# A change to a kernel

A Trainium2 kernel in raw Bass. Each change is traced through the code before it is run; then its result is given, and at the end why.

## The inputs

From the reference program:

~~~python
D_MODEL = 1024
BATCH = 1
SEQ = 512
DEPTH = 1
DEC_BATCH = 1
DEC_SEQ = 32
PAST_LEN = 256
CHUNK = 64
N_META = 16
ROPE_THETA = 500000.0
EPS = 1e-6
QBLOCK = 128
A_HEADS = 8
A_NOPE = 64
A_ROPE = 32
A_V = 64
A_QRANK = 256
A_KVRANK = 128
A_SCALE = (A_NOPE + A_ROPE) ** -0.5
B_HEADS = 8
B_HEAD_DIM = 64
B_ROT = B_HEAD_DIM // 4
B_SCALE = B_HEAD_DIM ** -0.5
IDX_HEADS = 8
IDX_DIM = 64
IDX_ROT = IDX_DIM // 4
IDX_TOPK = 256
IDX_W_SCALE = (IDX_HEADS * IDX_DIM) ** -0.5
PEER_HEADS = 8
PEER_DKEY = 128
N_KEYS = 128
N_EXPERTS = N_KEYS * N_KEYS
PEER_TOPK = 16
PEER_BLOCK = 256
IN_SPLITS = (A_QRANK, A_KVRANK, A_ROPE, B_HEADS * B_HEAD_DIM, B_HEAD_DIM, B_HEAD_DIM,
             IDX_HEADS * IDX_DIM, IDX_HEADS, IDX_DIM, D_MODEL, D_MODEL)
IN_COLS = A_QRANK + A_KVRANK + A_ROPE + B_HEADS * B_HEAD_DIM + 2 * B_HEAD_DIM + IDX_HEADS * IDX_DIM + IDX_HEADS + IDX_DIM + 2 * D_MODEL
kernel_name = 'hybrid_mla_dsa_peer_stream_step'
~~~

The reference program's inputs, by name, type and shape:

~~~text
x_prompt: float32 [1, 512, 1024]
x_sample: float32 [1, 32, 1024]
cache_a_latent: float32 [1, 1, 256, 128]
cache_a_kpe: float32 [1, 1, 256, 32]
cache_b_k: float32 [1, 1, 256, 64]
cache_b_v: float32 [1, 1, 256, 64]
cache_b_idx_k: float32 [1, 1, 256, 64]
meta_tokens: float32 [16, 1024]
ln1_g: float32 [1, 1024]
w_in: float32 [1, 1024, 3688]
a_q_norm_g: float32 [1, 256]
a_kv_norm_g: float32 [1, 128]
a_w_uq: float32 [1, 256, 768]
a_w_ukv: float32 [1, 128, 1024]
a_qk_g: float32 [1, 2, 96]
b_qk_g: float32 [1, 2, 64]
w_o_a: float32 [1, 512, 1024]
w_o_b: float32 [1, 512, 1024]
w_out: float32 [1, 1024, 1024]
ln2_g: float32 [1, 1024]
peer_wq: float32 [1, 1024, 1024]
peer_subkeys: float32 [1, 8, 2, 128, 64]
peer_u: float32 [1, 16384, 1024]
peer_v: float32 [1, 16384, 1024]
~~~

## The kernel

This version passes the check below. Parts that the changes do not touch are left out, as marked.

~~~python
import numpy as np
import concourse.bass as bass
from concourse import mybir
F32 = mybir.dt.float32
F32R = mybir.dt.float32r
BF16 = mybir.dt.bfloat16
U32 = mybir.dt.uint32
ALU = mybir.AluOpType
ACT = mybir.ActivationFunctionType
AX_X = mybir.AxisListType.X
P = 128
D = 1024
DC = D // P
SEQ, DEC, META, PAST = 512, 32, 16, 256
TOK = SEQ + DEC + META
NQ = SEQ + DEC
NT = 5
KEYS = META + SEQ + PAST + DEC
KPROMPT = META + SEQ
KCACHE = KPROMPT
KSAMPLE = KPROMPT + PAST
CHUNK = 64
EPS = 1e-6
THETA = 500000.0
H = 8
NOPE, ROPE, AV = 64, 32, 64
AQK = NOPE + ROPE
QRANK, KVRANK = 256, 128
HD = 64
BROT = HD // 4
A_SCALE = AQK ** -0.5
B_SCALE = HD ** -0.5
IDX_SCALE = (H * HD) ** -0.5
TOPK_P = min(256, SEQ // 4)
TOPK_S = min(256, (PAST + DEC) // 4)
C_KV = QRANK
C_KPE = C_KV + KVRANK
C_B = C_KPE + ROPE
NPAIR = H + 1
C_BV = C_B + NPAIR * 2 * HD
C_IW = C_BV + HD
COLS = C_IW + H
PJ = COLS // 4
assert PJ * 4 == COLS and PJ <= 512
NKEY = 128
PH = 8
TOPE = 16
SLOTS = PH * TOPE
HALF = NQ // 2
HIDE = -1e30
NEG = -3.0e38
TAKEN = -3.3e38
SEEN = -3.2e38
GAINS = KVRANK + ROPE + NPAIR * HD + AQK + NOPE
G_KPE = KVRANK
G_B = G_KPE + ROPE
G_Q = G_B + NPAIR * HD
G_KN = G_Q + AQK
TABS = 2 * ROPE + 2 * BROT
def rows_of(t):
    return P if t < 4 else DEC + META
def queries_of(t):
    return P if t < 4 else DEC
def key_columns(t):
    if t < 4:
        return [(0, P, META + P * t)]
    if t == 4:
        return [(0, DEC, KSAMPLE), (DEC, META, 0)]
    return [(0, P, KCACHE + P * (t - 5))]
class Plan:
    def __init__(self, nc, at):
        self.nc, self.at = nc, at
    def __call__(self, name, shape, dt=F32):
        size = int(np.prod(shape[1:])) * (2 if dt == BF16 else 4)
        size = (size + 31) // 32 * 32
        t = self.nc.alloc_sbuf_tensor_at(name, shape, dt, offset=self.at)
        self.at += size
        return t
BASE = 16512
class Chain:
    def __init__(self, eng):
        self.eng, self.n = eng, {}
    def __call__(self, ins, sem):
        ins.then_inc(sem, 1)
        self.n[sem.name] = self.n.get(sem.name, 0) + 1
        self.eng.wait_ge(sem, self.n[sem.name])
def mid(ap, n):
    return ap.unsqueeze(1).to_broadcast([ap.shape[0], n, ap.shape[1]])
def last(ap, n):
    return ap.unsqueeze(2).to_broadcast([ap.shape[0], ap.shape[1], n])
def project(nc, io, m, sem):
# ... lines 92 to 116 left out
    psum = lambda name, shape: nc.psum_tensor(name, shape, F32)
    with psum("ps_x", [P, DC, P]) as ps_x, psum("ps_pj", [P, 2, 512]) as ps_pj, \
            psum("ps_tr", [P, 2, 4, P]) as ps_tr, psum("ps_mm", [P, 2, 512]) as ps_mm, nc.Block() as block:
        s_x = [sem(f"a_x{t}") for t in range(NT)]
        s_win = [sem(f"a_win{c}") for c in range(4)]
# ... lines 122 to 158 left out
        before = {6: 5, 0: 6, 1: 0, 2: 1, 3: 2, 4: 3}
        def pair(buf, g):
            return buf[:, C_B + 2 * HD * g:C_B + 2 * HD * (g + 1)]
        @block.sync
        def _(sp):
            def load_x(t):
                if t < 4:
                    sp.dma_start(x2[t % 2][:, :], io.x_prompt[P * t:P * (t + 1), :]).then_inc(s_x[t], 16)
                else:
                    sp.dma_start(x2[t % 2][0:DEC, :], io.x_sample[:, :]).then_inc(s_x[t], 16)
                    sp.dma_start(x2[t % 2][DEC:DEC + META, :], io.meta_tokens[:, :]).then_inc(s_x[t], 16)
# ... lines 170 to 181 left out
            for t in range(NT):
# ... lines 183 to 186 left out
                buf = pr[t % 2]
                for dst, c0, n in ((0, C_KV, KVRANK), (1, C_KPE, ROPE), (2, C_B + 2 * HD * H, HD),
                                   (3, C_BV, HD), (4, C_B + 2 * HD * H + HD, HD)):
                    if t < 4:
                        sp.dma_start(io.new_p[dst][META + P * t:META + P * (t + 1), :],
                                     buf[:, c0:c0 + n]).then_inc(s_out[t % 2], 16)
                    else:
                        sp.dma_start(io.new_s[dst][:, :], buf[0:DEC, c0:c0 + n]).then_inc(s_out[0], 16)
                        sp.dma_start(io.new_p[dst][0:META, :],
                                     buf[DEC:DEC + META, c0:c0 + n]).then_inc(s_out[0], 16)
            sp.wait_ge(s_out[0], 16 * 5 * 4)
            sp.wait_ge(s_out[1], 16 * 5 * 2)
        @block.gpsimd
        def _(pool):
            nc.gpsimd.memset(ident[:, :], 0.0).then_inc(s_ident, 1)
            pool.wait_ge(s_ident, 1)
            nc.gpsimd.affine_select(out=ident[:, :], in_=ident[:, :], compare_op=ALU.not_equal, fill=1.0,
                                    base=0, pattern=[[-1, P]], channel_multiplier=1).then_inc(s_ident, 1)
        @block.scalar
        def _(act):
            act.dma_start(m.bik[0:HD, KCACHE:KSAMPLE], io.bk_t[:, :]).then_inc(s_cache, 16)
# ... lines 208 to 210 left out
            def root(n_sem, r_sem, n, dst, src):
                act.wait_ge(n_sem, n)
                nc.scalar.activation(dst, src, ACT.Sqrt).then_inc(r_sem, 1)
            def proj_out(t, quarters):
                r = rows_of(t)
                for c in quarters:
                    act.wait_ge(s_proj, 4 * t + c + 1)
                    if c == 0 and t >= 2:
                        act.wait_ge(s_out[t % 2], 16 * 5 * (t // 2))
                        act.wait_ge(s_tr, index[(t - 2, "pair", 2)] + 1)
                    nc.scalar.copy(pr[t % 2][0:r, PJ * c:PJ * (c + 1)],
                                   ps_pj[0:r, c % 2, 0:PJ]).then_inc(s_pr, 1)
            def tr_out(key):
# ... lines 224 to 228 left out
                if kind == "lat":
# ... lines 230 to 233 left out
                    for j in range(2):
                        nc.scalar.activation(cq[:, j, 0:r], bank[:, j, 0:r], ACT.Copy, scale=qg[:, j:j + 1])
                    nc.scalar.copy(lat[:, 0:r], bank[:, 2, 0:r]).then_inc(s_trc, 1)
                    return
                moves = []
                for r0, nr, k0 in key_columns(t):
                    if kind == "pair" and g == 2:
                        moves.append((m.bik[:, k0:k0 + nr], bank[:, 0, r0:r0 + nr]))
                    if kind == "k":
                        moves.append((m.kt[0:AQK, 4 * g:4 * g + 4, k0:k0 + nr], bank[0:AQK, :, r0:r0 + nr]))
                nq = queries_of(t)
                if kind == "pair" and g < 2:
                    moves.append((m.biq[:, 4 * g:4 * g + 4, P * t:P * t + nq], bank[:, :, 0:nq]))
                if kind == "q":
                    moves.append((m.qt[0:AQK, 4 * g:4 * g + 4, P * t:P * t + nq], bank[0:AQK, :, 0:nq]))
                for i, (dst, src) in enumerate(moves):
                    ins = nc.scalar.copy(dst, src)
                ins.then_inc(s_trc, 1)
            def mm_out(t, kind):
                r = rows_of(t) if t < NT else P
                for j in range(2):
                    act.wait_ge(s_mm, mm_index[(t, kind, j)] + 1)
                    if kind == "q":
                        if j == 0 and t:
                            act.wait_ge(s_tr, index[(t - 1, "q", 1)] + 1)
                        nc.scalar.copy(qf[0:r, 4 * j:4 * j + 4, :],
                                       ps_mm[0:r, j, 0:4 * AQK].rearrange("p (h c) -> p h c", h=4)
                                       ).then_inc(s_mmc, 1)
                    else:
                        if j == 0 and t in before:
                            act.wait_ge(s_tr, index[(before[t], "k", 1)] + 1)
                        kv = ps_mm[0:r, j, :].rearrange("p (h c) -> p h c", h=4)
                        nc.scalar.copy(kf[0:r, 4 * j:4 * j + 4, 0:NOPE], kv[:, :, 0:NOPE])
                        nc.scalar.copy(m.va[0:r, t, 4 * j:4 * j + 4, :], kv[:, :, NOPE:]).then_inc(s_mmc, 1)
            def root_latents(t):
                root(s_ms_l, s_rt_l, t + 1, stp[:, 2, 0:2], stp[:, 1, 0:2])
            def root_rows(t):
                lo = 0 if t < NT else 16
                root(s_ms_q, s_rt_q, turn_of[t] + 1, stq[:, 2, lo:24], stq[:, 1, lo:24])
# ... lines 273 to 301 left out
            act.wait_ge(s_cache, 16 * 4)
        @block.vector
        def _(dve):
            step = Chain(dve)
# ... lines 306 to 310 left out
            def x_scale(t):
                r = rows_of(t)
                dve.wait_ge(s_x[t], 16 if t < 4 else 32)
                if t:
                    dve.wait_ge(s_xT, DC * t)
                step(v.tensor_tensor_reduce(out=xs[0:r, :], in0=x2[t % 2][0:r, :], in1=x2[t % 2][0:r, :],
                                            scale=1.0, scalar=0.0, op0=ALU.mult, op1=ALU.add,
                                            accum_out=stx[0:r, 0:1]), s_step)
                v.tensor_scalar(stx[:, 1:2], stx[:, 0:1], 1.0 / D, EPS, ALU.mult, ALU.add).then_inc(s_ms_x, 1)
                dve.wait_ge(s_rt_x, t + 1)
                step(v.reciprocal(stx[:, 3:4], stx[:, 2:3]), s_step)
                step(v.tensor_scalar(xs[0:r, :], x2[t % 2][0:r, :], stx[0:r, 3:4], None, ALU.mult), s_xs)
            def hT_out(t):
                r = rows_of(t)
                for j in range(2):
                    dve.wait_ge(s_xT, DC * t + 4 * (j + 1))
                    v.tensor_tensor(m.ht[:, 4 * j:4 * j + 4, P * t:P * t + r], ps_x[:, 4 * j:4 * j + 4, 0:r],
                                    last(ln1[:, 4 * j:4 * j + 4], r), ALU.mult).then_inc(s_hT, 1)
            def rotate(x, cos, sin, n, half):
                r = x.shape[0]
                a = t1[0:r, 0:2 * n * half].rearrange("p (n k) -> p n k", n=n)
                b = t2[0:r, 0:2 * n * half].rearrange("p (n k) -> p n k", n=n)
                v.tensor_tensor(a, x, mid(cos, n), ALU.mult)
                v.tensor_tensor(b[:, :, 0:half], x[:, :, half:2 * half], mid(sin[:, 0:half], n), ALU.mult)
                step(v.tensor_tensor(b[:, :, half:2 * half], x[:, :, 0:half],
                                     mid(sin[:, half:2 * half], n), ALU.mult), s_step)
                return v.tensor_tensor(x, a, b, ALU.add)
# ... lines 338 to 428 left out
            for t in range(NT):
# ... lines 430 to 434 left out
                if t + 1 < NT:
                    latent_norm(t + 1)
        @block.tensor
        def _(pe):
            def x_transposes(t):
                r = rows_of(t)
                pe.wait_ge(s_xs, t + 1)
                if t:
                    pe.wait_ge(s_hT, 2 * t)
                for c in range(DC):
                    nc.tensor.transpose(ps_x[:, c, 0:r], xs[0:r, P * c:P * (c + 1)],
                                        ident[0:r, 0:r]).then_inc(s_xT, 1)
            def projection(t, quarters=range(4)):
                r = rows_of(t)
                pe.wait_ge(s_hT, 2 * t + 2)
                for c in quarters:
                    if t == 0:
                        pe.wait_ge(s_win[c], 16)
                    if 4 * t + c >= 2:
                        pe.wait_ge(s_pr, 4 * t + c - 1)
                    for k in range(DC):
                        ins = nc.tensor.matmul(ps_pj[0:r, c % 2, 0:PJ], m.ht[:, k, P * t:P * t + r],
                                               w_tok[:, c, k, :], start=(k == 0), stop=(k == DC - 1))
                    ins.then_inc(s_proj, 1)
# ... lines 459 to 518 left out
def attend(nc, io, m, sem):
# ... lines 520 to 539 left out
    N = len(units)
# ... lines 541 to 544 left out
    TURN, VALUES, LAG = 2, 3, 3
# ... lines 546 to 548 left out
    def keys(t):
        return (0, META + P * (t + 1)) if t < 4 else (KPROMPT, PAST + DEC)
    def blocks(t):
        if t < 4:
            return [(META + P * j, P, j) for j in range(t + 1)] + [(0, META, None)]
        return [(0, P, 5), (P, P, 6), (PAST, DEC, 4)]
    def value(kind, h, r, j):
        if kind == "mla":
            return m.va[0:r, j, h, :] if j is not None else vm[0:r, AV * h:AV * (h + 1)]
        return m.vb[0:r, j, :] if j is not None else vm[0:r, H * AV:]
    def halves(buf, t):
        q, nk = queries_of(t), keys(t)[1]
        return buf[0:q, 0:nk].rearrange("p (a k) -> p a k", a=2)
    psum = lambda name, shape: nc.psum_tensor(name, shape, F32)
    with psum("ps_sc", [P, 2, 2, 512]) as ps_sc, psum("ps_pt", [P, 4, P]) as ps_pt, \
            psum("ps_o", [P, 2, 512]) as ps_o, psum("ps_g", [P, 512]) as ps_g, nc.Block() as block:
        s_wg = [sem("b_wg0"), sem("b_wg1")]
        s_gate = sem("b_gate")
# ... lines 567 to 578 left out
        s_o = sem("b_o")
        @block.sync
        def _(sp):
            sp.dma_start(vm[:, 0:H * AV], m.va[DEC:DEC + META, 4, :, :].rearrange("p h c -> p (h c)")).then_inc(s_vm, 16)
            sp.dma_start(vm[:, H * AV:], m.vb[DEC:DEC + META, 4, :]).then_inc(s_vm, 16)
            for i in range(2 * DC):
                if i >= 2:
                    sp.wait_ge(s_gate, 2 * (i - 1))
                sp.dma_start(wg[i % 2][:, :, :], io.w_gate[i, :, :, :]).then_inc(s_wg[i % 2], 16)
        def turned_at(j, r, q):
            return ps_pt[0:r, j, 0:q] if j < 4 else ps_g[0:r, 0:q]
        def wait_consumed(eng, n):
            if n in idx_no:
                eng.wait_ge(s_rel, idx_no[n] + 1)
            else:
                eng.wait_ge(s_logit, att_no[n] + 1)
        @block.tensor
        def _(pe):
            def scores(n):
# ... lines 598 to 612 left out
            def turn(n):
                t, kind, h = units[n]
                q, i = queries_of(t), att_no[n]
                pe.wait_ge(s_prob, i + 1)
                if t == 3 and h == 0:
                    pe.wait_ge(s_gatec, len(gates))
                for j, (c, r, _) in enumerate(blocks(t)):
                    ins = nc.tensor.transpose(turned_at(j, r, q), prob[i % 3][0:q, c:c + r], ident[0:q, 0:q])
                ins.then_inc(s_pt, 1)
            def values(n):
# ... lines 623 to 625 left out
                pe.wait_ge(s_ptc, i + 1)
                if h == 0 and t:
                    pe.wait_ge(s_o, 2 * t - 1 + x)
                if i == 0:
# ... lines 630 to 635 left out
            def gate(g):
                i, hf = gates[g]
                if hf == 0:
                    pe.wait_ge(s_wg[i % 2], 16 * (i // 2 + 1))
                if g:
                    pe.wait_ge(s_gatec, g)
                for k in range(DC):
                    ins = nc.tensor.matmul(ps_g[:, 0:HALF], wg[i % 2][:, k, :], m.ht[:, k, HALF * hf:HALF * (hf + 1)],
                                           start=(k == 0), stop=(k == DC - 1))
                ins.then_inc(s_gate, 1)
            for n in range(N + VALUES):
# ... lines 647 to 652 left out
                if n in gate_at:
                    gate(gate_at[n])
        @block.scalar
        def _(act):
            def unit(n):
# ... lines 658 to 669 left out
                if i >= 3:
                    act.wait_ge(s_pt, i - 2)
                if h == 0 and t >= 2:
                    act.wait_ge(s_o, 2 * (t - 2) + 1 + x)
                nk = keys(t)[1]
                nc.scalar.activation(prob[i % 3][0:q, 0:nk], logit[i % 3][0:q, 0:nk], ACT.Exp,
                                     bias=mx[0:q, i % 3, 1:2], scale=A_SCALE if x == 0 else B_SCALE,
                                     accum_out=total[0:q, t % 2, x, h:h + 1]).then_inc(s_prob, 1)
            def turned(n):
                t, kind, h = units[n]
                q, i = queries_of(t), att_no[n]
                act.wait_ge(s_pt, i + 1)
                if i >= 2:
                    act.wait_ge(s_pv, i - 1)
                bl = blocks(t)
                full = sum(r == P for _, r, _ in bl)
                nc.scalar.copy(probT[i % 2][:, 0:full, 0:q], ps_pt[:, 0:full, 0:q])
                r = bl[-1][1]
                nc.scalar.copy(probT[i % 2][0:r, full, 0:q], turned_at(full, r, q)).then_inc(s_ptc, 1)
            for n in range(N + TURN):
                if n - TURN in att_no:
# ... lines 691 to 693 left out
                if n - 1 in gate_at:
                    g = gate_at[n - 1]
                    i, hf = gates[g]
                    act.wait_ge(s_gate, g + 1)
                    nc.scalar.copy(m.sg[:, i // DC, i % DC, HALF * hf:HALF * (hf + 1)],
                                   ps_g[:, 0:HALF]).then_inc(s_gatec, 1)
        @block.vector
        def _(dve):
            step = Chain(dve)
            v = nc.vector
            def index_unit(n):
                t, _, h = units[n]
                q, nk = queries_of(t), keys(t)[1]
                i = idx_no[n]
                dve.wait_ge(s_rel, i + 1)
                w = m.iw[0:q, t, h:h + 1]
                if h == 0:
                    step(v.tensor_scalar(score[0:q, 0:nk], rel[i % 2][0:q, 0:nk], w, None, ALU.mult), s_acc)
                else:
                    step(v.scalar_tensor_tensor(out=score[0:q, 0:nk], in0=rel[i % 2][0:q, 0:nk], scalar=w,
                                                in1=score[0:q, 0:nk], op0=ALU.mult, op1=ALU.add), s_acc)
            def hide_ahead(t):
                if t < 4:
                    nk = keys(t)[1]
                    step(v.memset(score[0:CHUNK, nk - CHUNK:nk], NEG), s_step)
            def choose_some(t, h):
                q, nk = queries_of(t), keys(t)[1]
                sc = score[0:q, 0:nk]
                rounds = (TOPK_P if t < 4 else TOPK_S) // 8
                assert rounds <= 2 * H
                for _ in range(2 * h, min(2 * h + 2, rounds)):
                    step(v.max(best[0:q, :], sc), s_step)
                    step(v.match_replace(sc, best[0:q, :], sc, TAKEN), s_step)
            def hide_unchosen(t):
                q, nk = queries_of(t), keys(t)[1]
                sc = score[0:q, 0:nk]
                step(v.tensor_scalar(biasB[0:q, 0:nk], sc, SEEN, HIDE, ALU.is_gt, ALU.mult), s_step)
                if t < 4:
                    step(v.tensor_tensor(biasB[0:q, 0:nk], biasB[0:q, 0:nk], biasA[0:q, KPROMPT - nk:], ALU.add),
                         s_step)
            def logits(n):
# ... lines 735 to 746 left out
                step(v.tensor_tensor_reduce(out=halves(logit[i % 3], t), in0=ps_sc[0:q, n % 2, :, 0:nk // 2],
                                            in1=bias, scale=1.0, scalar=NEG, op0=ALU.add, op1=ALU.max,
                                            accum_out=mx[0:q, i % 3, 0:1]), s_logit)
                v.tensor_scalar(mx[0:q, i % 3, 1:2], mx[0:q, i % 3, 0:1],
                                -(A_SCALE if kind == "mla" else B_SCALE), None, ALU.mult).then_inc(s_max, 1)
            def normalise(n):
                t, kind, _ = units[n]
                q, x = queries_of(t), 0 if kind == "mla" else 1
                dve.wait_ge(s_pv, att_no[n] + 1)
                step(v.reciprocal(inv[0:q, :], total[0:q, t % 2, x, :]), s_step)
                step(v.tensor_tensor(m.oab[0:q, t, x, :].rearrange("p (h c) -> p h c", h=H),
                                     ps_o[0:q, x, :].rearrange("p (h c) -> p h c", h=H),
                                     last(inv[0:q, :], AV), ALU.mult), s_o)
            step(v.memset(biasA[:, :], 0.0), s_step)
            step(v.memset(biasA[0:CHUNK, KPROMPT - CHUNK:], HIDE), s_step)
            for n in range(N + LAG):
# ... lines 763 to 774 left out
                k = n - LAG
                if k >= 0 and units[k][1] != "index" and units[k][2] == H - 1:
                    normalise(k)
def merge(nc, io, m, sem):
# ... lines 779 to 794 left out
    assert lo.at <= m.temps
    hrows = m.hrows = Plan(nc, m.temps)("hrows", [P, NT, D])
    m.wq0 = Plan(nc, lo.at)("wq0", [P, DC, P])
    m.after_wq0 = lo.at + DC * P * 4
# ... lines 799 to 801 left out
    with nc.psum_tensor("ps_m", [P, 8, 512], F32) as ps, nc.Block() as block:
# ... lines 803 to 818 left out
        s_h2 = sem("c_h2")
        @block.sync
        def _(sp):
            for x in range(2):
                sp.dma_start(wo[0][:, x, :, :], io.w_o[0, x, :, :, :]).then_inc(s_wo[0], 16)
            for x in range(2):
                sp.dma_start(wo[1][:, x, :, :], io.w_o[1, x, :, :, :]).then_inc(s_wo[1], 16)
            sp.dma_start(m.x[:, 0:4, :], io.x_prompt[:, :].rearrange("(t p) d -> p t d", p=P)).then_inc(s_x, 16)
            sp.dma_start(m.x[0:DEC, 4, :], io.x_sample[:, :]).then_inc(s_x, 16)
            sp.dma_start(ln2[:, :], io.ln2[:, :]).then_inc(s_ln, 16)
            for c in range(2):
                sp.dma_start(w_out[:, c, :, :], io.w_out[c, :, :, :]).then_inc(s_wout[c], 16)
            sp.dma_start(m.wq0[:, :, :], io.peer_wq[0, :, :, :]).then_inc(m.s_wq0, 16)
        @block.tensor
        def _(pe):
            for t in range(NT):
# ... lines 835 to 841 left out
                                                  ident[0:q, 0:q])
                    ins.then_inc(s_ot, 1)
            pe.wait_ge(s_otc, 2 * NT)
            for n in range(2 * DC):
                j, hf = n // 2, n % 2
                b = 2 * (n % 4)
                if n % 8 == 0:
                    pe.wait_ge(s_wo[n // 8], 32)
                if n >= 4:
                    pe.wait_ge(s_mt, n - 3)
                for x in range(2):
                    for k in range(4):
                        ins = nc.tensor.matmul(ps[:, b + x, 0:HALF], wo[j // 4][:, x, k, P * (j % 4):P * (j % 4 + 1)],
                                               ot[:, x, k, HALF * hf:HALF * (hf + 1)], start=(k == 0), stop=(k == 3))
                ins.then_inc(s_z, 1)
            pe.wait_ge(s_mt, 2 * DC)
            def out(t):
                q = queries_of(t)
                for c in range(2):
                    if t == 0:
                        pe.wait_ge(s_wout[c], 16)
                    n = 2 * t + c
                    if n >= 4:
                        pe.wait_ge(s_res, n - 3)
                    for k in range(DC):
                        ins = nc.tensor.matmul(ps[0:q, n % 4, :], mt[:, k, P * t:P * t + q], w_out[:, c, k, :],
                                               start=(k == 0), stop=(k == DC - 1))
                    ins.then_inc(s_y, 1)
            def turn(t):
                q = queries_of(t)
                pe.wait_ge(s_xs, t + 1)
                for c in range(DC):
                    n = 2 * t + c // 4
                    if c % 4 == 0 and n >= 4:
                        pe.wait_ge(s_h2, n - 3)
                    ins = nc.tensor.transpose(ps[:, 4 + n % 4, P * (c % 4):P * (c % 4) + q],
                                              hrows[0:q, t, P * c:P * (c + 1)], ident[0:q, 0:q])
                    if c % 4 == 3:
                        ins.then_inc(s_hT, 1)
            out(0)
            for t in range(NT):
                if t + 1 < NT:
                    out(t + 1)
                turn(t)
        @block.scalar
        def _(act):
            for n in range(2 * NT):
                t, x = n // 2, n % 2
                q = queries_of(t)
                act.wait_ge(s_ot, n + 1)
                nc.scalar.copy(ot[:, x, :, P * t:P * t + q],
                               ps[:, n % 8, :].rearrange("p (c k) -> p c k", c=4)[:, :, 0:q]).then_inc(s_otc, 1)
            for n in range(2 * DC):
                if n >= 2:
                    act.wait_ge(s_mt, n - 1)
                nc.scalar.activation(sg[:, n % 2, :, :], m.sg[:, :, n // 2, HALF * (n % 2):HALF * (n % 2 + 1)],
                                     ACT.Sigmoid).then_inc(s_sig, 1)
            for t in range(NT):
                act.wait_ge(s_ms, t + 1)
                nc.scalar.activation(st[:, 2:3], st[:, 1:2], ACT.Sqrt).then_inc(s_rt, 1)
        @block.vector
        def _(dve):
            step = Chain(dve)
            v = nc.vector
            step(v.memset(st[:, :], 1.0), s_step)
            for n in range(2 * DC):
                j, hf = n // 2, n % 2
                dve.wait_ge(s_sig, n + 1)
                dve.wait_ge(s_z, n + 1)
                step(v.tensor_tensor(part[:, :, :], sg[:, n % 2, :, :], ps[:, 2 * (n % 4):2 * (n % 4) + 2, 0:HALF],
                                     ALU.mult), s_step)
                step(v.tensor_tensor(mt[:, j, HALF * hf:HALF * (hf + 1)], part[:, 0, :], part[:, 1, :], ALU.add),
                     s_mt)
            dve.wait_ge(s_x, 32)
            dve.wait_ge(s_ln, 16)
            def residual(t):
                q = queries_of(t)
                for c in range(2):
                    n = 2 * t + c
                    dve.wait_ge(s_y, n + 1)
                    step(v.tensor_tensor(m.x[0:q, t, 512 * c:512 * (c + 1)], ps[0:q, n % 4, :],
                                         m.x[0:q, t, 512 * c:512 * (c + 1)], ALU.add), s_res)
            def norm(t):
                q = queries_of(t)
                step(v.tensor_tensor_reduce(out=hrows[0:q, t, :], in0=m.x[0:q, t, :], in1=m.x[0:q, t, :], scale=1.0,
                                            scalar=0.0, op0=ALU.mult, op1=ALU.add, accum_out=st[0:q, 0:1]), s_step)
                v.tensor_scalar(st[:, 1:2], st[:, 0:1], 1.0 / D, EPS, ALU.mult, ALU.add).then_inc(s_ms, 1)
                dve.wait_ge(s_rt, t + 1)
                step(v.reciprocal(st[:, 3:4], st[:, 2:3]), s_step)
                step(v.scalar_tensor_tensor(out=hrows[0:q, t, :], in0=m.x[0:q, t, :], scalar=st[0:q, 3:4],
                                            in1=ln2[0:q, :], op0=ALU.mult, op1=ALU.mult), s_xs)
            def columns(t):
                q = queries_of(t)
                for j in range(2):
                    n = 2 * t + j
                    dve.wait_ge(s_hT, n + 1)
                    v.tensor_copy(m.h2t[:, 4 * j:4 * j + 4, P * t:P * t + q],
                                  ps[:, 4 + n % 4, :].rearrange("p (c k) -> p c k", c=4)[:, :, 0:q]
                                  ).then_inc(s_h2, 1)
            for t in range(NT):
                residual(t)
                norm(t)
                if t:
                    columns(t - 1)
            columns(NT - 1)
def queries(nc, io, m, sem):
    m.qh = Plan(nc, m.low)("qh", [P, PH, NQ])
    m.keyb = Plan(nc, m.after_wq0)("keyb", [P, PH, 2, NKEY])
    hi = Plan(nc, m.temps + NT * D * 4)
    wq = [m.wq0] + [hi(f"wq{i}", [P, DC, P]) for i in (1, 2)]
    m.s_key = sem("q_key")
    with nc.psum_tensor("ps_q", [P, 2, 2, 512], F32) as ps, nc.Block() as block:
        s_wq = [m.s_wq0] + [sem(f"q_wq{i}") for i in (1, 2)]
        s_q = sem("q_q")
        s_zero = sem("q_zero")
        s_qc = sem("q_qc")
        @block.sync
        def _(sp):
            for h in range(1, PH):
                if h >= 3:
                    sp.wait_ge(s_q, h - 2)
                sp.dma_start(wq[h % 3][:, :, :], io.peer_wq[h, :, :, :]).then_inc(s_wq[h % 3], 16)
        @block.gpsimd
        def _(pool):
            nc.gpsimd.memset(m.keyb[:, :, :, :], 0.0).then_inc(s_zero, 1)
            pool.wait_ge(s_zero, 1)
            for a in range(2):
                pool.dma_start(m.keyb[HD * a:HD * (a + 1), :, a, :], io.subkeys[a, :, :, :]).then_inc(m.s_key, 16)
        @block.tensor
        def _(pe):
            for h in range(PH):
                pe.wait_ge(s_wq[h % 3], 16 * (h // 3 + 1))
                if h >= 2:
                    pe.wait_ge(s_qc, h - 1)
                for hf in range(2):
                    for k in range(DC):
                        ins = nc.tensor.matmul(ps[:, h % 2, hf, 0:HALF], wq[h % 3][:, k, :],
                                               m.h2t[:, k, HALF * hf:HALF * (hf + 1)],
                                               start=(k == 0), stop=(k == DC - 1))
                ins.then_inc(s_q, 1)
        @block.scalar
        def _(act):
            for h in range(PH):
                act.wait_ge(s_q, h + 1)
                nc.scalar.copy(m.qh[:, h, :].rearrange("p (a k) -> p a k", a=2),
                               ps[:, h % 2, :, 0:HALF]).then_inc(s_qc, 1)
SG = SLOTS // 4
TILE_COLS = [SLOTS] * 4 + [SG]
FIRST = [SLOTS * t for t in range(NT)]
NCOL = sum(TILE_COLS)
BATCH = 8
URING = 8
VRING = 13
LAG = 10
WLAG = 2
DRING = 4
PARTS = 21
assert NCOL % BATCH == 0 and SG % BATCH == 0
def tile_of(c):
    return min(c // SLOTS, NT - 1)
def retrieve(nc, io, m, sem):
    pl = Plan(nc, m.after_x)
    sc = [pl(f"sc{i}", [P, PH, 2, NKEY]) for i in range(2)]
    work = pl("work", [P, NKEY * 2])
    cand = pl("cand", [P, PH, TOPE * TOPE])
    hot = cand[:, :, :].rearrange("p h (i j) -> p (h i) j", i=TOPE)
    top = pl("top", [P, PH, TOPE])
    val = pl("val", [P, PH, 2, TOPE])
    ind = pl("ind", [P, PH, 2, TOPE], U32)
    pos = pl("pos", [P, PH, TOPE], U32)
    posb = pl("posb", [P, 2, SLOTS], U32)
    posf = pl("posf", [P, 2, SLOTS])
    indf = pl("indf", [P, PH, 2, TOPE])
    num = pl("num", [P, TOPE])
    pick = pl("pick", [P, 2, SLOTS])
    ssum = pl("ssum", [P, 2, PH])
    chosen = pl("chosen", [P, NT, 2, SLOTS])
    hsample = pl("hsample", [P, D])
    assert pl.at <= m.after_wq0, pl.at
    pl = Plan(nc, m.after_wq0 + PH * 2 * NKEY * 4)
    diag = pl("diag", [P, DRING, P])
    assert pl.at <= m.temps, pl.at
    pl = Plan(nc, m.temps + NT * D * 4)
    dots = pl("dots", [P, NCOL])
    gel = pl("gel", [P, NCOL])
    weight = pl("weight", [P, NCOL])
    sel = pl("sel", [P, DEC])
    chosen_s = pl("chosen_s", [P, 2, SG])
    urows = [pl(f"urows{i}", [P, D]) for i in range(URING)]
    vrows = [pl(f"vrows{i}", [P, D]) for i in range(VRING)]
    assert pl.at <= m.end, pl.at
    keyb, ident, hrows = m.keyb, m.ident, m.hrows
    def slots_of(t):
        return chosen[:, t, :, :] if t < NT - 1 else chosen_s[:, :, :]
    with nc.psum_tensor("ps_v", [P, 2, 2, 512], F32) as ps_v, \
            nc.psum_tensor("ps_k", [P, 2, 512], F32) as ps_k, nc.Block() as block:
        s_num = sem("d_num")
        s_s = sem("d_s")
        s_sc = sem("d_sc")
        s_used = sem("d_used")
        s_step = sem("d_step")
        s_shift = sem("d_shift")
        s_exp = sem("d_exp")
        s_pick = sem("d_pick")
        s_sel = sem("d_sel")
        s_rows = sem("d_rows")
        s_move = sem("d_move")
        s_u = [sem(f"d_u{i}") for i in range(URING)]
        s_v = [sem(f"d_v{i}") for i in range(VRING)]
        s_dot = sem("d_dot")
        s_gelu = sem("d_gelu")
        s_w = sem("d_w")
        s_diag = sem("d_diag")
        s_pv = sem("d_pv")
        s_y = sem("d_y")
        s_out = sem("d_out")
        @block.sync
        def _(sp):
            for g in range(4):
                sp.dma_start(hsample[DEC * g:DEC * (g + 1), :], hrows[0:DEC, NT - 1, :]).then_inc(s_rows, 16)
            sp.wait_ge(s_pick, NT)
            for g in range(4):
                sp.dma_start(chosen_s[DEC * g:DEC * (g + 1), :, :],
                             chosen[0:DEC, NT - 1, :, SG * g:SG * (g + 1)]).then_inc(s_move, 16)
            for t in range(NT):
                sp.wait_ge(s_y, 2 * t + 2)
                dst = io.y_prompt[P * t:P * (t + 1), :] if t < 4 else io.y_sample[:, :]
                sp.dma_start(dst, m.x[0:queries_of(t), t, :]).then_inc(s_out, 16)
            sp.wait_ge(s_out, 16 * NT)
        @block.gpsimd
        def _(pool):
            nc.gpsimd.iota(num[:, :], [[1, TOPE]], base=0, channel_multiplier=0,
                           allow_small_or_imprecise_dtypes=True).then_inc(s_num, 1)
            def index(c):
                t = tile_of(c)
                k = c - FIRST[t]
                return bass.IndirectOffsetOnAxis(ap=slots_of(t)[:, 0, k:k + 1].bitcast(U32), axis=0)
            for i in range(NCOL + LAG):
                if i < NCOL:
                    t = tile_of(i)
                    if i == FIRST[t]:
                        pool.wait_ge(s_pick, t + 1)
                        if t == NT - 1:
                            pool.wait_ge(s_move, 16 * 4)
                    if i >= URING:
                        pool.wait_ge(s_dot, i - URING + 1)
                    pool.indirect_dma_start(urows[i % URING][:, :], None, io.peer_u[:, :], index(i)
                                            ).then_inc(s_u[i % URING], 16)
                c = i - LAG
                if c >= 0:
                    if c >= VRING:
                        pool.wait_ge(s_pv, c - VRING + 1)
                    pool.indirect_dma_start(vrows[c % VRING][:, :], None, io.peer_v[:, :], index(c)
                                            ).then_inc(s_v[c % VRING], 16)
        @block.tensor
        def _(pe):
            def scores(t):
                q = queries_of(t)
                for g in range(4):
                    n = 4 * t + g
                    if n >= 2:
                        pe.wait_ge(s_sc, n - 1)
                    for i in range(2):
                        ins = nc.tensor.matmul(ps_k[0:q, g % 2, 2 * NKEY * i:2 * NKEY * (i + 1)],
                                               m.qh[:, 2 * g + i, P * t:P * t + q],
                                               keyb[:, 2 * g + i, :, :].rearrange("p a k -> p (a k)"),
                                               start=True, stop=True)
                    ins.then_inc(s_s, 1)
            def mix(c):
                t = tile_of(c)
                k, r = c - FIRST[t], queries_of(t)
                if k == 0 and t >= 2:
                    pe.wait_ge(s_y, 2 * (t - 1))
                pe.wait_ge(s_diag, c + 1)
                pe.wait_ge(s_v[c % VRING], 16 * (c // VRING + 1))
                for j in range(2):
                    ins = nc.tensor.matmul(ps_v[0:r, t % 2, j, :], diag[:, c % DRING, 0:r],
                                           vrows[c % VRING][:, 512 * j:512 * (j + 1)],
                                           start=(k == 0), stop=(k == TILE_COLS[t] - 1))
                ins.then_inc(s_pv, 1)
            pe.wait_ge(m.s_key, 32)
            scores(0)
            scores(1)
            for c in range(NCOL):
                t = tile_of(c)
                if c == FIRST[t] and t + 2 < NT:
                    scores(t + 2)
                mix(c)
        @block.scalar
        def _(act):
            def copy_scores(t):
                q = queries_of(t)
                if t >= 2:
                    act.wait_ge(s_used, t - 1)
                for g in range(4):
                    act.wait_ge(s_s, 4 * t + g + 1)
                    nc.scalar.copy(sc[t % 2][0:q, 2 * g:2 * g + 2, :, :].rearrange("p h a k -> p (h a k)"),
                                   ps_k[0:q, g % 2, :]).then_inc(s_sc, 1)
            def exponentials(t):
                q = queries_of(t)
                act.wait_ge(s_shift, t + 1)
                nc.scalar.activation(top[0:q, :, :], top[0:q, :, :], ACT.Exp).then_inc(s_exp, 1)
            copy_scores(0)
            copy_scores(1)
            exponentials(0)
            for b in range(NCOL // BATCH):
                c0 = BATCH * b
                t = tile_of(c0)
                if c0 == FIRST[t] and t + 2 < NT:
                    copy_scores(t + 2)
                if c0 - FIRST[t] == 12 * BATCH and t + 1 < NT:
                    exponentials(t + 1)
                act.wait_ge(s_dot, c0 + BATCH)
                nc.scalar.activation(gel[:, c0:c0 + BATCH], dots[:, c0:c0 + BATCH],
                                     ACT.Gelu_apprx_tanh).then_inc(s_gelu, 1)
                act.wait_ge(s_w, b + 1)
                if t == NT - 1:
                    act.wait_ge(s_sel, 1)
                r = queries_of(t)
                for c in range(c0, c0 + BATCH):
                    if c >= DRING:
                        act.wait_ge(s_pv, c - DRING + 1)
                    nc.scalar.activation(diag[:, c % DRING, 0:r], (ident if t < NT - 1 else sel)[:, 0:r], ACT.Copy,
                                         scale=weight[:, c:c + 1]).then_inc(s_diag, 1)
        @block.vector
        def _(dve):
            step = Chain(dve)
            v = nc.vector
            def top16(values, where, src, scratch):
                step(v.max(values[:, 0:8], src), s_step)
                v.max_index(where[:, 0:8], values[:, 0:8], src)
                step(v.match_replace(scratch, values[:, 0:8], src, TAKEN), s_step)
                step(v.max(values[:, 8:16], scratch), s_step)
                return v.max_index(where[:, 8:16], values[:, 8:16], scratch)
            def choose(t, part):
                q = queries_of(t)
                if part < PH:
                    if part == 0:
                        dve.wait_ge(s_sc, 4 * t + 4)
                    for a in range(2):
                        ins = top16(val[0:q, part, a, :], ind[0:q, part, a, :], sc[t % 2][0:q, part, a, :],
                                    work[0:q, NKEY * a:NKEY * (a + 1)])
                    step(ins, s_step if part < PH - 1 else s_used)
                elif part == PH:
                    c4 = cand[0:q].rearrange("p h (i j) -> p h i j", i=TOPE)
                    step(v.tensor_tensor(c4, val[0:q, :, 0, :].unsqueeze(3).to_broadcast([q, PH, TOPE, TOPE]),
                                         val[0:q, :, 1, :].unsqueeze(2).to_broadcast([q, PH, TOPE, TOPE]), ALU.add),
                         s_step)
                elif part <= 2 * PH:
                    h = part - PH - 1
                    step(top16(top[0:q, h, :], pos[0:q, h, :], cand[0:q, h, :], work[0:q, :]), s_step)
                elif part == 2 * PH + 1:
                    v.tensor_copy(ssum[0:q, 0, :], top[0:q, :, 0])
                    step(v.tensor_scalar(posb[0:q, 0, :], pos[0:q].rearrange("p h k -> p (h k)"), 4, None,
                                         ALU.logical_shift_right), s_step)
                    v.tensor_tensor(top[0:q], top[0:q], last(ssum[0:q, 0, :], TOPE), ALU.subtract).then_inc(s_shift, 1)
                    step(v.tensor_scalar(posb[0:q, 1, :], pos[0:q].rearrange("p h k -> p (h k)"), TOPE - 1, None,
                                         ALU.bitwise_and), s_step)
                    v.tensor_copy(posf[0:q], posb[0:q])
                    step(v.tensor_copy(indf[0:q], ind[0:q]), s_step)
                elif part <= 2 * PH + 3:
                    a = part - 2 * PH - 2
                    hot4 = hot[0:q].rearrange("p (h i) j -> p h i j", h=PH)
                    if t == 0 and a == 0:
                        dve.wait_ge(s_num, 1)
                    step(v.tensor_tensor(hot[0:q], last(posf[0:q, a, :], TOPE), mid(num[0:q, :], SLOTS),
                                         ALU.is_equal), s_step)
                    step(v.tensor_tensor(hot4, hot4, indf[0:q, :, a, :].unsqueeze(2).to_broadcast([q, PH, TOPE, TOPE]),
                                         ALU.mult), s_step)
                    step(v.tensor_reduce(pick[0:q, a, :], hot[0:q], AX_X, ALU.add), s_step)
                else:
                    v.scalar_tensor_tensor(out=chosen[0:q, t, 0, :].bitcast(U32), in0=pick[0:q, 0, :], scalar=float(NKEY),
                                           in1=pick[0:q, 1, :], op0=ALU.mult, op1=ALU.add)
                    dve.wait_ge(s_exp, t + 1)
                    step(v.tensor_reduce(ssum[0:q, 0, :], top[0:q], AX_X, ALU.add), s_step)
                    step(v.reciprocal(ssum[0:q, 1, :], ssum[0:q, 0, :]), s_step)
                    step(v.tensor_tensor(chosen[0:q, t, 1, :].rearrange("p (h k) -> p h k", h=PH), top[0:q],
                                         last(ssum[0:q, 1, :], TOPE), ALU.mult), s_pick)
            def dot(c):
                t = tile_of(c)
                h = hrows[:, t, :] if t < NT - 1 else hsample[:, :]
                if c == FIRST[NT - 1]:
                    dve.wait_ge(s_rows, 16 * 4)
                dve.wait_ge(s_u[c % URING], 16 * (c // URING + 1))
                v.tensor_tensor_reduce(out=urows[c % URING][:, :], in0=urows[c % URING][:, :], in1=h, scale=1.0, scalar=0.0,
                                       op0=ALU.mult, op1=ALU.add, accum_out=dots[:, c:c + 1]).then_inc(s_dot, 1)
            def weights(b):
                t = tile_of(BATCH * b)
                k = BATCH * b - FIRST[t]
                dve.wait_ge(s_gelu, b + 1)
                if t == NT - 1 and k == 0:
                    dve.wait_ge(s_move, 16 * 4)
                v.tensor_tensor(weight[:, BATCH * b:BATCH * (b + 1)], gel[:, BATCH * b:BATCH * (b + 1)],
                                slots_of(t)[:, 1, k:k + BATCH], ALU.mult).then_inc(s_w, 1)
            def finish(t):
                q = queries_of(t)
                dve.wait_ge(s_pv, FIRST[t] + TILE_COLS[t])
                for j in range(2):
                    v.tensor_tensor(m.x[0:q, t, 512 * j:512 * (j + 1)], ps_v[0:q, t % 2, j, :],
                                    m.x[0:q, t, 512 * j:512 * (j + 1)], ALU.add).then_inc(s_y, 1)
            v.tensor_reduce(sel[:, :], ident[:, :].rearrange("p (g t) -> p t g", g=4), AX_X, ALU.add).then_inc(s_sel, 1)
            for part in range(PARTS):
                choose(0, part)
            for c in range(NCOL):
                t = tile_of(c)
                k = c - FIRST[t]
                dot(c)
                if c % BATCH == WLAG - 1 and c >= BATCH:
                    weights(c // BATCH - 1)
                if k % 5 == 4 and k // 5 < PARTS and t + 1 < NT:
                    choose(t + 1, k // 5)
                if k == 24 and t:
                    finish(t - 1)
            weights(NCOL // BATCH - 1)
            finish(NT - 1)
class Names:
    pass
def hybrid_step(nc, io):
    m = Names()
    m.end = 229344
    pl = Plan(nc, BASE)
    m.ident = pl("ident", [P, P])
    m.low = pl.at
    m.ht = pl("ht", [P, DC, TOK])
    m.keep = pl.at
    m.kt = pl("kt", [P, H, KEYS])
    m.qt = pl("qt", [P, H, NQ])
    m.biq = pl("biq", [P, H, NQ])
    m.bik = pl("bik", [P, KEYS])
    m.va = pl("va", [P, 7, H, AV])
    m.vb = pl("vb", [P, 7, HD])
    m.iw = pl("iw", [P, NT, H])
    m.temps = pl.at
    sem = nc.alloc_semaphore
    project(nc, io, m, sem)
    attend(nc, io, m, sem)
    merge(nc, io, m, sem)
    queries(nc, io, m, sem)
    retrieve(nc, io, m, sem)
def rotary_tables():
    pos = np.concatenate([META + np.arange(SEQ), PAST + np.arange(DEC), np.arange(META)]).astype(np.float32)
    parts = []
    for rot in (ROPE, BROT):
        half = rot // 2
        inv = np.float32(THETA) ** (-np.arange(half, dtype=np.float32) * np.float32(2.0 / rot))
        ang = pos[:, None] * inv.astype(np.float32)[None, :]
        c, s = np.cos(ang), np.sin(ang)
        parts += [c, c, -s, s]
    flat = np.zeros((NT * P, TABS), np.float32)
    flat[:TOK] = np.concatenate(parts, axis=1)
    return flat.reshape(NT, P, TABS).transpose(1, 0, 2)
def lay_out(x):
    a = {k: np.asarray(v) for k, v in x.items()}
    rows = lambda w: w.reshape(-1, P, w.shape[-1]).transpose(1, 0, 2)
    w_in = a["w_in"][0]
    cut = np.cumsum([QRANK, KVRANK, ROPE, H * HD, HD, HD, H * HD, H, HD, D])
    cq, ckv, kpe, bq, bk, bv, iq, iw, ik, ga, gb = np.split(w_in, cut, axis=1)
    pairs = np.stack([np.concatenate([bq, bk], 1).reshape(D, NPAIR, HD),
                      np.concatenate([iq, ik], 1).reshape(D, NPAIR, HD)], axis=2).reshape(D, -1)
    gate = np.concatenate([ga, gb], 1).reshape(DC, P, 2 * DC, P).transpose(2, 1, 0, 3)
    w_o = np.stack([rows(a["w_o_a"][0]), rows(a["w_o_b"][0])])
    g = a["a_qk_g"][0]
    gains = np.concatenate([a["a_kv_norm_g"][0], g[1, NOPE:], np.tile(a["b_qk_g"][0, 0], H), a["b_qk_g"][0, 1],
                            g[0], g[1, :NOPE]])
    return {
        "x_prompt": a["x_prompt"][0], "x_sample": a["x_sample"][0], "meta_tokens": a["meta_tokens"],
        "w_tok": np.concatenate([cq, ckv, kpe, pairs, bv, iw], 1).reshape(DC, P, 4, PJ).transpose(2, 1, 0, 3),
        "w_gate": gate,
        "tabs": rotary_tables(),
        "gains": np.broadcast_to(gains, (P, GAINS)),
        "ln1": a["ln1_g"][0].reshape(DC, P).T, "ln2": np.broadcast_to(a["ln2_g"][0], (P, D)),
        "q_gain": a["a_q_norm_g"][0].reshape(2, P).T,
        "w_uq": rows(a["a_w_uq"][0]), "w_ukv": a["a_w_ukv"][0],
        "lat_t": a["cache_a_latent"][0, 0].T, "cache_kpe": a["cache_a_kpe"][0, 0],
        "bk_t": a["cache_b_k"][0, 0].T, "ik_t": a["cache_b_idx_k"][0, 0].T, "cache_bv": a["cache_b_v"][0, 0],
        "w_o": w_o.reshape(2, P, 4, 2, 512).transpose(3, 0, 1, 2, 4),
        "w_out": rows(a["w_out"][0]).reshape(P, DC, 2, 512).transpose(2, 0, 1, 3),
        "peer_wq": a["peer_wq"][0].reshape(DC, P, PH, P).transpose(2, 1, 0, 3),
        "subkeys": a["peer_subkeys"][0].transpose(1, 3, 0, 2),
        "peer_u": a["peer_u"][0], "peer_v": a["peer_v"][0],
    }
_OUTS = [("y_prompt", (SEQ, D)), ("y_sample", (DEC, D))]
_OUTS += [(f"new_{s}_{i}", (n, w)) for s, n in (("p", META + SEQ), ("s", DEC))
          for i, w in enumerate((KVRANK, ROPE, HD, HD, HD))]
def kernel(**inputs):
    import concourse.bacc as bacc
    from concourse.bass_utils import run_bass_kernel_spmd
    nc = bacc.Bacc("TRN2", target_bir_lowering=False, num_devices=1)
    io = Names()
    arrays = {}
    for name, a in lay_out(inputs).items():
        a = np.ascontiguousarray(a)
        arrays[f"in_{name}"] = a
        t = nc.dram_tensor(f"in_{name}", a.shape, mybir.dt.from_np(a.dtype), kind="ExternalInput").ap()
        io.__dict__[name] = t
    outs = {}
    for name, shape in _OUTS:
        outs[name] = nc.dram_tensor(f"out_{name}", shape, F32, kind="ExternalOutput").ap()
    io.y_prompt, io.y_sample = outs["y_prompt"], outs["y_sample"]
    io.new_p = [outs[f"new_p_{i}"] for i in range(5)]
    io.new_s = [outs[f"new_s_{i}"] for i in range(5)]
    hybrid_step(nc, io)
    got = run_bass_kernel_spmd(nc, [arrays], core_ids=[0]).results[0]
    y = [got["out_y_prompt"][None], got["out_y_sample"][None]]
    return tuple(y + [got[f"out_{name}"][None, None] for name, _ in _OUTS[2:]])
~~~

## The check

Each version is built for the chip and then run in the instruction-level simulator with its race detector on. The run must end, and the outputs must be finite and agree with the reference within bounds. A version can fail by a data race, a semaphore race, a deadlock, NaN or inf, wrong values, a read of memory that it has not written, or a refusal by the build. The simulator fills memory that was never written with NaN and refuses most reads of bytes that still belong to an earlier tile.

## Change 1, to the kernel above

~~~diff
--- before.py
+++ after.py
@@ -1034,7 +1034,8 @@
     def slots_of(t):
         return chosen[:, t, :, :] if t < NT - 1 else chosen_s[:, :, :]
     with nc.psum_tensor("ps_v", [P, 2, 2, 512], F32) as ps_v, \
-            nc.psum_tensor("ps_k", [P, 2, 512], F32) as ps_k, nc.Block() as block:
+            nc.psum_tensor("ps_k", [P, 2, 512], F32) as ps_k, \
+            nc.psum_tensor("ps_h", [P, D], F32) as ps_h, nc.Block() as block:
         s_num = sem("d_num")
         s_s = sem("d_s")
         s_sc = sem("d_sc")
@@ -1046,6 +1047,7 @@
         s_sel = sem("d_sel")
         s_rows = sem("d_rows")
         s_move = sem("d_move")
+        s_h = sem("d_h")
         s_u = [sem(f"d_u{i}") for i in range(URING)]
         s_v = [sem(f"d_v{i}") for i in range(VRING)]
         s_dot = sem("d_dot")
@@ -1141,8 +1143,17 @@
                 q = queries_of(t)
                 act.wait_ge(s_shift, t + 1)
                 nc.scalar.activation(top[0:q, :, :], top[0:q, :, :], ACT.Exp).then_inc(s_exp, 1)
+            def rows_out(t):
+                if t:
+                    act.wait_ge(s_dot, FIRST[t])
+                if t == NT - 1:
+                    act.wait_ge(s_rows, 16 * 4)
+                h = hrows[:, t, :] if t < NT - 1 else hsample[:, :]
+                for j in range(2):
+                    nc.scalar.copy(ps_h[:, 512 * j:512 * (j + 1)], h[:, 512 * j:512 * (j + 1)]).then_inc(s_h, 1)
             copy_scores(0)
             copy_scores(1)
+            rows_out(0)
             exponentials(0)
             for b in range(NCOL // BATCH):
                 c0 = BATCH * b
@@ -1151,6 +1162,8 @@
                     copy_scores(t + 2)
                 if c0 - FIRST[t] == 12 * BATCH and t + 1 < NT:
                     exponentials(t + 1)
+                if c0 == FIRST[t] and t:
+                    rows_out(t)
                 act.wait_ge(s_dot, c0 + BATCH)
                 nc.scalar.activation(gel[:, c0:c0 + BATCH], dots[:, c0:c0 + BATCH],
                                      ACT.Gelu_apprx_tanh).then_inc(s_gelu, 1)
@@ -1219,11 +1232,10 @@
                                          last(ssum[0:q, 1, :], TOPE), ALU.mult), s_pick)
             def dot(c):
                 t = tile_of(c)
-                h = hrows[:, t, :] if t < NT - 1 else hsample[:, :]
-                if c == FIRST[NT - 1]:
-                    dve.wait_ge(s_rows, 16 * 4)
+                if c == FIRST[t]:
+                    dve.wait_ge(s_h, 2 * t + 2)
                 dve.wait_ge(s_u[c % URING], 16 * (c // URING + 1))
-                v.tensor_tensor_reduce(out=urows[c % URING][:, :], in0=urows[c % URING][:, :], in1=h, scale=1.0, scalar=0.0,
+                v.tensor_tensor_reduce(out=urows[c % URING][:, :], in0=urows[c % URING][:, :], in1=ps_h[:, :], scale=1.0, scalar=0.0,
                                        op0=ALU.mult, op1=ALU.add, accum_out=dots[:, c:c + 1]).then_inc(s_dot, 1)
             def weights(b):
                 t = tile_of(BATCH * b)
~~~

### Trace

1. The hunks, in order.
- Hunk 1 opens a third PSUM tensor `ps_h`, [P, 1024] F32, beside `ps_v` [P, 2, 2, 512] and `ps_k` [P, 2, 512].
- Hunk 2 allocates semaphore `s_h`, named "d_h".
- Hunk 3 adds `rows_out(t)` on ScalarE: two copies of 512 columns from `hrows[:, t, :]` or `hsample` into `ps_h`, each incrementing `s_h`; `rows_out(0)` is called before `exponentials(0)`.
- Hunk 4 calls `rows_out(t)` at the first batch of tiles 1 to 4.
- Hunk 5 removes the VectorE wait on `s_rows`, adds a wait on `s_h`, and makes `in1` of the dot `ps_h[:, :]`.

2. PSUM space. Per partition, `ps_v` is 2*2*512*4 = 8192 bytes, which is 4 banks. `ps_k` is 4096 bytes, 2 banks. `ps_h` is 1024*4 = 4096 bytes, 2 banks. The sum is 16384 bytes, exactly the 8 banks of 2 KiB. Earlier phases open their PSUM tensors in `with` blocks: `ps_q` closes before `retrieve` starts, and `ps_m` used all 8 banks the same way. Each tensor is a whole number of banks, so no bank is shared between tensors. The space fits with nothing left over.

3. Semaphore count. One name is added, "d_h". Counts for `retrieve` are 20 single names plus URING 8 and VRING 13, with the new one. The other phases allocate through `nc.alloc_semaphore` and release nothing in the printed code. The Trainium skill gives 256 per core. `retrieve` has about 42, `queries` 6, `merge` roughly 15, `project` a few dozen and `attend` about 16, so the total stays below the 256 on the core, of which some are reserved. The name "d_h" collides with no printed name.

4. Operand legality of the copy. ScalarE reads SBUF fp32 and writes PSUM fp32, a 4-byte dtype, which the Trainium skill's PSUM page allows. `ps_h[:, 0:512]` is bank 0 of the tensor and `ps_h[:, 512:1024]` bank 1; each copy stays within one bank.

5. Operand legality of the dot. `in0` is `urows` in SBUF, `in1` is `ps_h` in PSUM, `out` is SBUF, and `accum_out` is SBUF. The same page allows a VectorE instruction at most one tensor input from PSUM; here it is one. The read covers 1024 fp32 over two banks. Is a VectorE read across banks refused? The passing `hT_out` reads `ps_x[:, 4 * j:4 * j + 4, 0:r]`, which is 4*128*4 = 2048 bytes, one bank, so it does not answer. The passing `logits` reads `ps_sc[0:q, n % 2, :, 0:nk // 2]`, spanning two banks, in this very instruction; and the advanced-details page says trn2 allows reading several PSUM banks with one instruction. `turned` likewise stays in one. The multi-bank read is legal.

6. First trip, t = 0. `rows_out(0)` waits on nothing and reads `hrows[:, 0, :]`. Who wrote it? `merge`'s `norm(0)` on VectorE, in an earlier Block. The original dot read it with no wait inside `retrieve`, but on VectorE. Is the ScalarE read ordered? The SP queue in `retrieve` already reads `hrows[0:DEC, NT - 1, :]` from another engine with no wait in this phase, which rests on the Block boundary. There is also a chain in the code: `norm` steps on `s_xs`, PE's `turn` waits on it, `s_hT` and `s_h2` follow. In `queries`, ScalarE waits `s_q` behind PE matmuls on `m.h2t`; `copy_scores(0)` also precedes `rows_out(0)` and waits `s_s >= 1..4`, whose matmuls read `m.qh`. The data is written before it is read.

7. PSUM reuse on the first write. `ps_h` may lie over banks of `ps_q`, which PE wrote and ScalarE evacuated in `queries`. ScalarE's copies there increment `s_qc`; ScalarE itself is strict FIFO, and `copy_scores(0)` and `copy_scores(1)` come first. Layout order `ps_v` (4 banks), `ps_k`, `ps_h` puts `ps_h` at banks 6 and 7 if allocated in sequence, while `ps_q` took 4 banks at the start. Either way the Block boundary lies between.

8. First reader. `dot(0)` has c == FIRST[0] == 0 and waits `s_h >= 2`. `rows_out(0)` makes two increments. ScalarE alone increments `s_h`, in queue order, so 2 means both copies completed. Dots 1 to 127 follow on the VectorE queue, after that wait.

9. Deadlock at the start. ScalarE reaches `rows_out(0)` after `copy_scores(0)` and `copy_scores(1)`. Those need `s_s` up to 8, from `scores(0)` and `scores(1)`, which need `s_sc` n-1 only and `m.s_key`. VectorE's `choose(0, part)` runs before `dot(0)`; its final part waits `s_exp >= 1`. `exponentials(0)` comes after `rows_out(0)`, and `rows_out(0)` has no wait, so it proceeds. No cycle.

10. Rewrite at t = 1. At b = 16, c0 = 128 = FIRST[1]. ScalarE calls `copy_scores(3)`, then tests `c0 - FIRST[t] == 96` (no), then `rows_out(1)` waits `s_dot >= 128`. Dots 0 to 127 each increment `s_dot` at completion, so all reads of tile 0's rows are done. VectorE at `dot(128)` waits `s_h >= 4`. Does anything ahead of `rows_out(1)` in ScalarE need `dot(128)` or later? The previous batch b = 15 waited `s_dot >= 128`, then `s_w >= 16`.

11. That wait deserves hand work. `s_w >= 16` is met by `weights(15)`, which VectorE issues when `c % 8 == WLAG - 1 == 1` and c >= 8: `weights(c // 8 - 1)`, so `weights(15)` is issued at c = 129, after `dot(128)` and `dot(129)`. In VectorE's order: `dot(128)`, then `dot(129)`, then `weights(15)`. ScalarE at b = 15 stands at `act.wait_ge(s_w, b + 1)`, that is 16, and only later loops to b = 16 and `rows_out(1)`. `dot(128)` now waits `s_h >= 4`, while `s_h` is 2.

12. Is there another path to `s_h` 4 or `s_w` 16? `s_h` is incremented only in `rows_out`; the calls are t = 0 before the loop and t = 1 at b = 16. `s_w` is incremented only in `weights`; calls before c = 129 go up to `weights(14)` at c = 121, giving `s_w` = 15. The call `weights(NCOL // BATCH - 1)` is after the loop. So ScalarE waits for `weights(15)`, which is behind `dot(128)` on VectorE, and `dot(128)` waits for ScalarE's `rows_out(1)`. Both queues are in order, by the Trainium skill's PSUM page (strict FIFO for ScalarE and VectorE). The cycle closes on every schedule. In the old code `dot(128)` waited only on `s_u` here, so VectorE could run ahead to c = 129.

13. Remaining places. Up to b = 14 no trouble arises: `weights(14)` sits at c = 121, in tile 0. `finish(0)` at k == 24 of tile 1 is never reached. At t = 4 `rows_out` takes the moved `s_rows >= 64` wait before reading `hsample`, which would be correct if reached. Bank conflicts on `ps_h` are excluded by the `s_dot` and `s_h` pairs: ScalarE writes only when VectorE's earlier reads are complete.

14. Weighing. Space, operands, the first load of `ps_h` and its reuse guards hold. The certain fault is the wait cycle at the tile 0 to tile 1 boundary: ScalarE at `act.wait_ge(s_w, 16)`, VectorE at `dve.wait_ge(s_h, 4)`. No race or wrong value is met earlier. The forecast is a deadlock.

Verdict before the run: it deadlocks (chance of passing: 3 in 100).

### Result

The version deadlocked.

~~~text
DeadlockException: Deadlock detected!
simulate(): machine quiescent with 5 timeline(s) still parked — deadlock:
  Core 0: ACT waits for DVE, DVE waits for ACT.
  Core 0: ACT is stuck at I-12368 (EventSemaphore, just before kernel.py:1177): d_w (Sem214) is 15 and must be >= 16. DVE I-14190 (TensorTensor, kernel.py:1246) would add 1, but comes 5 instructions after I-14185, where DVE is stuck; 52 more instructions would add to it.
  Core 0: DVE is stuck at I-14185 (EventSemaphore, just before kernel.py:1238): d_h (Sem190) is 2 and must be >= 4. ACT I-12394 (TensorCopy, kernel.py:1153) would add 1, but comes 14 instructions after I-12368, where ACT is stuck; 7 more instructions would add to it.
  Core 0: PE is stuck at I-10329 (EventSemaphore, just before kernel.py:1120): d_diag (Sem215) is 120 and must be >= 121. ACT I-12369 (Activation, kernel.py:1177) would add 1, but comes 1 instruction after I-12368, where ACT is stuck; 423 more instructions would add to it.
  Core 0: PL is stuck at I-6505 (RegisterMove, just before kernel.py:1090): d_dot (Sem212) is 128 and must be >= 129. DVE I-16112 (ISA, kernel.py:1238) would add 1, but comes 2 instructions after I-14185, where DVE is stuck; 415 more instructions would add to it.
  Core 0: SP is stuck at I-5456 (DMACopy, kernel.py:1066): d_pick (Sem186) is 2 and must be >= 5. DVE I-14662 (TensorTensor, kernel.py:1231) would add 1, but comes 382 instructions after I-14185, where DVE is stuck; 2 more instructions would add to it.
~~~

## Trying a fix

Step 12 found this cycle: ACT's d_w stands at 15 of 16 and DVE's d_h at 2 of 4. The call's place is the fault. It must precede `act.wait_ge(s_w, b + 1)` in each tile's last batch, at all four boundaries.

~~~diff
--- before.py
+++ after.py
@@ -1163,9 +1163,9 @@
                 if c0 - FIRST[t] == 12 * BATCH and t + 1 < NT:
                     exponentials(t + 1)
-                if c0 == FIRST[t] and t:
-                    rows_out(t)
                 act.wait_ge(s_dot, c0 + BATCH)
                 nc.scalar.activation(gel[:, c0:c0 + BATCH], dots[:, c0:c0 + BATCH],
                                      ACT.Gelu_apprx_tanh).then_inc(s_gelu, 1)
+                if c0 + BATCH in FIRST[1:]:
+                    rows_out(t + 1)
                 act.wait_ge(s_w, b + 1)
                 if t == NT - 1:
~~~

At b = 15, 31, 47 and 63 the rows are copied once `s_dot` reaches 128, 256, 384 and 512, before ScalarE needs the weights that follow the next tile's first dots. `s_h` still ends at 10. No reader of the old rows remains, and `s_rows` depends on no later work. The remaining risk is a fault in the two-bank read or in values that the deadlock hid; the operand forms make that small. Chance of passing: 93 in 100.

The patched version passed the check.

The run confirms that the wait cycle is gone at all four boundaries and that nothing hidden behind it fails the check; the patched version was not run on a chip. The patch cures the fault and keeps the change whole. The last batch's `diag` copies now queue behind the row copies. "It must precede" holds while VectorE's order stays. Issuing that batch's `weights` before the next tile's first `dot`, with the call left where change 1 put it, would not be enough: at b = 16 `copy_scores(3)` stands ahead of `rows_out(1)` and waits for `scores(3)`, which PE issues after `mix(127)`. The load of that column's `vrows` stands behind GpSimd's wait for `s_dot >= 130`, which needs `dot(128)` and `dot(129)`. The trace did not follow this second cycle; the patch removes it too, since the row copies now come before `copy_scores(3)`.

## Why change 1 failed

An increment must not sit behind a wait that depends on it. The rule comes from the code; the Trainium skill's PSUM page states that the ScalarE and VectorE queues are strict FIFO, so a chip would hang as well (not run). Before the change each tile's rows had their own place in `hrows` or `hsample`, so the dots could run into the next tile without ScalarE.

The trace in hindsight. Step 11 decided it, by placing `weights(15)` behind `dot(128)`, and step 12 by showing no other increment. One step is false. Step 3 says "20 single names plus URING 8 and VRING 13, with the new one" and "about 42": the printed list has 18 single names, 19 with `s_h`, so 40 in all. Its "roughly 15" for `merge` is low too: the printed waits and increments there use 18 names, and `s_wo` and `s_wout` are pairs, so 20. Nothing rests on either count. The failing run already showed that the build accepted the PSUM space, the semaphores and the dot's operands; the patched version keeps `ps_h` and its two-bank read and gives right values, so those doubts close for the check. Step 3's counts for `project` and `attend` rest on left-out lines, and step 7's bank placement was conditional.

To carry over. When a per-tile refill is put on an engine that also waits for a lagged consumer, run the tile boundary by hand: find at which column the lagged increment is issued, and whether the new wait stands ahead of it. Do the same for every other wait that stands ahead of the refill on its engine.
